# A change to a kernel

A Trainium2 kernel in Tile. Each change is traced through the code before it is run; then its result is given, and at the end why.

## The inputs

From the reference program:

~~~python
D_MODEL = 2048
BATCH = 1
SEQ = 512
DEPTH = 1
MEM_LEN = 256
EPS = 1e-6
NEG = -1e30
BIG = 1e30
NSA_HEADS = 8
NSA_KV_HEADS = 2
NSA_GROUP = NSA_HEADS // NSA_KV_HEADS
NSA_DK = 128
NSA_DV = 128
CMP_LEN = 32
CMP_STRIDE = 16
CMP_HIDDEN = 256
SEL_BLOCK = 64
SEL_TOP = 16
WINDOW = 512
NSA_QBLOCK = 64
GLA_HEADS = 4
GLA_DK = 128
GLA_DV = 256
GLA_GATE_RANK = 16
GLA_GATE_NORM = 16.0
GLA_CHUNK = 64
D_MIX = NSA_HEADS * NSA_DV + GLA_HEADS * GLA_DV
MEM_HEADS = 4
MEM_DH = 128
D_FF = -(-8 * D_MODEL // (3 * 256)) * 256
IN_SIZES = (
    NSA_HEADS * NSA_DK,
    NSA_KV_HEADS * NSA_DK, NSA_KV_HEADS * NSA_DV,
    NSA_KV_HEADS * NSA_DK, NSA_KV_HEADS * NSA_DV,
    NSA_KV_HEADS * NSA_DK, NSA_KV_HEADS * NSA_DV,
    3 * NSA_HEADS,
    GLA_HEADS * GLA_DK, GLA_HEADS * GLA_DK,
    GLA_HEADS * GLA_DV,
    GLA_GATE_RANK,
    GLA_HEADS * GLA_DV,
)
D_IN = sum(IN_SIZES)
kernel_name = 'hymba_nsa_gla_alibi_memory_block'
~~~

The reference program's inputs, by name, type and shape:

~~~text
x: float32 [1, 512, 2048]
mem: float32 [1, 256, 2048]
g_mix: float32 [1, 2048]
w_in: float32 [1, 2048, 5672]
b_nsa_gate: float32 [1, 24]
g_q: float32 [1, 128]
g_kc: float32 [1, 128]
g_ks: float32 [1, 128]
g_kw: float32 [1, 128]
pe_k: float32 [1, 32, 128]
pe_v: float32 [1, 32, 128]
w_ck1: float32 [1, 4096, 256]
w_ck2: float32 [1, 256, 128]
w_cv1: float32 [1, 4096, 256]
w_cv2: float32 [1, 256, 128]
g_nsa_out: float32 [1, 128]
w_gk2: float32 [1, 16, 512]
b_gk: float32 [1, 512]
g_gla_out: float32 [1, 256]
w_out: float32 [1, 2048, 2048]
g_cross: float32 [1, 2048]
g_mem: float32 [1, 2048]
w_cq: float32 [1, 2048, 512]
w_ck: float32 [1, 2048, 512]
w_cv: float32 [1, 2048, 512]
g_cq: float32 [1, 128]
g_ck: float32 [1, 128]
w_co: float32 [1, 512, 2048]
g_ffn: float32 [1, 2048]
w_gu: float32 [1, 2048, 11264]
w_down: float32 [1, 5632, 2048]
~~~

## The kernel

This version passes the check below. Parts that the changes do not touch are left out, as marked.

~~~python
import math
from contextlib import ExitStack
import numpy as np
import concourse.bass as bass
import concourse.tile as tile
from concourse import mybir
from concourse._compat import with_exitstack
F32 = mybir.dt.float32
F32R = mybir.dt.float32r
U32 = mybir.dt.uint32
AF = mybir.ActivationFunctionType
OP = mybir.AluOpType
# ... lines 13 to 16 left out
MEM = 256
NT = T // 128
# ... lines 19 to 28 left out
EPS = 1e-6
HEAD_SCALE = 128.0 ** -0.5
LEVELS = (64, 32, 16, 8, 4, 2, 1)
UM = {s: (n // 5, 256 * (n % 5)) for n, s in enumerate(LEVELS)}
UM[0] = 1, 512
POFF = (0, 128, 384, 768)
PTB = 1
MIX_ORDER = (0, 1, 4, 5, 2, 3, 8, 9, 10, 11, 12, 6, 13, 14, 15, 7)
IN_ORDER = (1, 2, 8, 3, 9, 4, 10, 5, 11, 6, 12, 7, 13)
TOFF = (0, 512, 896, 1152)
W_SUM, W_NORM, W_LEVEL = 3, 2, 2
FIRST_SUM, LAST_SUM = 70, 576
WARM = 18
X_AT = ("KV", (5, 6, 9, 8, 4, 11, 0, 3, 2, 7)), ("KS", (15, 12, 13, 14)), ("q1", (1,)), ("on", (10,))
OC = "M", "M", "on", "KV"
SV = {}
_n = 0
for _name, _w in (("g_mix", 16), ("g_cross", 16), ("g_mem", 16), ("g_ffn", 16), ("g_q", 1), ("g_kc", 1),
                  ("g_ks", 1), ("g_kw", 1), ("g_nsa", 1), ("g_gla", 2), ("b_gk", 4), ("g_cq", 1), ("g_ck", 1),
                  ("b_gate", 24), ("pe_k", 32), ("pe_v", 32), ("eps", 1), ("one", 1), ("valid", 4)):
    SV[_name] = (_n, _n + _w)
    _n += _w
NSV = _n
@with_exitstack
def hybrid_block(ctx: ExitStack, tc: tile.TileContext, x_t, mem_t, sv, cmat, umask, w_a, w_r67, w_v, w_vg, w_v3,
                 w_vsw, w_gk2, w_c1, w_c2, w_out, w_cq, w_ck, w_cv, w_co, w_gu, w_down, y_t):
    nc = tc.nc
    V, S, G, PE = nc.vector, nc.scalar, nc.gpsimd, nc.tensor
    const = ctx.enter_context(tc.tile_pool(name="const", bufs=1))
    held = ExitStack()
    pool_b = held.enter_context(tc.tile_pool(name="sbb", bufs=1))
    first = ExitStack()
    pool = first.enter_context(tc.tile_pool(name="sba", bufs=1, side="right"))
    LATE = {"X", "P", "PH", "PL", "Q", "n", "e", "st", "ss", "sm", "mn", "cf"}
    dram = ctx.enter_context(tc.tile_pool(name="dram", bufs=8, space=bass.MemoryType.DRAM))
    psp = ctx.enter_context(tc.tile_pool(name="ps", bufs=1, space=bass.MemoryType.PSUM))
    def sb(shape, tag, bufs, dt=F32):
        return (pool_b if tag in LATE else pool).tile(shape, dt, name=tag, tag=tag, bufs=bufs)
    def small(tag, bufs):
        return sb([128, 32], tag, bufs)
    def triple(tag):
        return small(tag, 2)[:, :3 * NT].rearrange("p (a i) -> p a i", i=NT)
    for tag, n, bufs in (("wh", 1024, 3), ("wl", 1024, 3), ("KS", 544, 4), ("w", 1024, 4)):
        sb([128, n], tag, bufs, F32R if tag in ("wh", "wl") else F32)
    ones_r = pool.tile([128, 128], F32R, name="ones_r")
    for tag, bufs in (("KV", 12), ("on", 3), ("q1", 2), ("rs", 1)):
        sb([128, 512], tag, bufs)
    cm = pool.tile([128, 640], F32, name="cm")
# ... lines 77 to 83 stand in the diff
    def row(tag, dt=F32):
        return sb([128, 512], tag, BUFS[tag], dt)
    last_mm = [None]
    def mm(*args, **kw):
        last_mm[0] = PE.matmul(*args, **kw)
    class Flows:
        def __init__(self):
            self.now, self.live, self.marks = 0, [], []
        def start(self, gen):
            f = [0, gen]
            self.live.append(f)
            self.step(f)
        def step(self, f):
            try:
                f[0] = self.now + next(f[1])
            except StopIteration:
                self.live.remove(f)
        def tick(self):
            self.now += 1
            while self.marks and self.marks[0][0] <= self.now:
                self.marks.pop(0)[1]()
            for f in list(self.live):
                if f[0] <= self.now:
                    self.step(f)
        def until(self, ready):
            while not ready():
                self.tick()
        def drain(self):
            self.until(lambda: not self.live)
    flows = Flows()
    td = [dram.tile([128, 2048], F32, name="td", tag="td", bufs=NK) for kp in range(NK)]
    def add_quarters(j, accumulate):
        dst = [td[i % NK][:, 1024 * (i // NK):1024 * (i // NK) + 1024] for i in (j, j - NK)]
        def go():
            if accumulate:
                i = G.dma_start(dst[0], dst[1] if j >= NK else w_down[1, j], accum_op=OP.add, max_dma_last_dim=2048)
            else:
                i = G.dma_start(dst[0], w_down[0 if j >= NK else 3, j % NK])
            tc.add_manual_dep(i.ins, last_mm[0].ins.name,
                              mybir.DependencyInfo(mybir.DependencyClass.Sync, mybir.DependencyReason.DATA),
                              reason="in its turn")
        return go
    gu0 = [dram.tile([128, 2048], F32, name="gu0", tag="gu0", bufs=KP) for kp in range(KP)]
    def add_block(kp, k):
        d = gu0[kp]
        def go():
            if k == 0:
                i = G.dma_start(d, w_gu[0, kp])
            else:
                dst, src = ((d[:, 512:1536], w_gu[0, kp, :, 1024:2048]), (d[:, 1536:2048], d[:, 512:1024]),
                            (d[:, 0:512], d[:, 1536:2048]))[k - 1]
                i = G.dma_start(dst, src, accum_op=OP.add, max_dma_last_dim=2048)
# ... lines 136 to 142 left out
    for n, (_, go) in enumerate(turns):
# ... lines 144 to 150 left out
    def split(hi, lo, src, gain=None):
        if gain is None:
            last_split[:] = S.copy(hi, src), V.tensor_sub(lo, src, hi)
        else:
            S.activation(hi, src, AF.Copy, scale=gain)
            V.scalar_tensor_tensor(lo, src, gain, hi, op0=OP.mult, op1=OP.subtract)
    def split_row(src, gain=None, tag="X"):
        pair = row(tag, F32R), row(tag, F32R)
        split(*pair, src, gain)
        return pair
    class Weights:
# ... lines 162 to 172 left out
        def fetch(self, p, i=None):
            a, cs = self.pieces(p)
            if p not in self.fetched:
                self.fetched[p] = sb([128, 1280], *self.raws[p]) if self.raws else sb([128, 1024], "w", 4)
            for c in cs if i is None else cs[i:i + 1]:
                nc.sync.dma_start(self.fetched[p][:, c], self.src[:, a + c.start:a + c.stop])
        def load(self):
# ... lines 180 to 183 left out
            hi, lo = sb([128, 1024], "wh", 3, F32R), sb([128, 1024], "wl", 3, F32R)
            for c in self.pieces(p)[1]:
                split(hi[:, c], lo[:, c], raw[:, c])
# ... lines 187 to 193 left out
    def mm3(ps, lhs, rhs, start, stop, again=False):
        mm(ps, lhs[0], rhs[0], start=start, stop=False, skip_group_check=again)
        mm(ps, lhs[0], rhs[1], start=False, stop=False, skip_group_check=again)
        mm(ps, lhs[1], rhs[0], start=False, stop=stop, skip_group_check=again)
    def part(pair, a, n):
        return pair[0][:, a:a + n], pair[1][:, a:a + n]
    def view(t, at, *dims):
        return bass.AP(tensor=t.tensor, offset=t.offset + at, ap=[list(t.ap[0])] + [list(d) for d in dims])
    def early(t, s):
        return view(t, 0, (2 * s, 128 // s), (256 + s, 2), (1, s))
    def late(t, s):
        return view(t, s, (2 * s, 128 // s), (256 - s, 2), (1, s))
    held_vecs = const.tile([128, 192], F32, name="vecs")
    vecs = held_vecs[:, :NSV]
    ident = const.tile([128, 128], F32, name="ident")
# ... lines 209 to 213 left out
    def vec(name, i=0, p=slice(0, 128)):
        a = SV[name][0] + i
        return vecs[p, a:a + 1]
    eps, one = vec("eps"), vec("one")
    ones = pool.tile([128, 64], F32, name="ones")
    G.memset(ones, 1.0)
    warm = bank("s")
    for i in range(WARM):
        mm(warm[:64, :64], ones, ones, start=True, stop=True)
    for a in (0, 64):
        S.copy(ones_r[:, a:a + 64], ones)
    gains = held_vecs[:, NSV:NSV + 2]
    V.tensor_scalar(gains[:, 0:1], vec("g_q"), -HEAD_SCALE, None, op0=OP.mult)
    V.tensor_scalar(gains[:, 1:2], vec("g_cq"), HEAD_SCALE, None, op0=OP.mult)
    g_q, g_cq = gains[:, 0:1], gains[:, 1:2]
    def inv_rms(dst, src, n, tmp):
        S.activation(dst, src, AF.Ln, bias=eps, scale=1.0 / n)
        S.activation(dst, dst, AF.Exp, scale=-0.5)
# ... lines 232 to 235 left out
    def column_sums(sq, cols=T, tag="n", ps="s", wait=1):
        hi, lo = row(tag, F32R)[:, :cols], row(tag, F32R)[:, :cols]
        split(hi, lo, sq)
        yield wait
        ps = bank(ps)[:, :cols]
        mm(ps, ones_r, hi, start=True, stop=False)
        mm(ps, ones_r, lo, start=False, stop=True)
        return ps
    def token_norm(ss, n, cols=T):
        rs = row("rs")[:, :cols]
        ps = yield from column_sums(ss, cols)
        inv_rms(rs, ps, n, row("n")[:, :cols])
        return rs
    def token_norm_col(ss, n, tiles, more=None):
        ps = bank("s")
        for i in range(tiles):
            if more is None:
                mm(ps[:, i:i + 1], ss[:, 128 * i:128 * i + 128], one, start=True, stop=True)
            else:
                for k, t in enumerate((ss, more)):
                    mm(ps[:, i:i + 1], view(t, 256 * (i // 2) + i % 2, (2, 128)), one, start=k == 0, stop=k == 1)
        rc = const.tile([128, 8], F32, name="rc", tag="rc", bufs=4)[:, :tiles]
        inv_rms(rc, ps[:, :tiles], n, const.tile([128, 32], F32, name="rt", tag="rt", bufs=1)[:, :tiles])
        return rc
    def head_norm(ps, rs, gain, dst, cols=T):
        q1 = row("q1")[:, :cols]
        if len(rs.shape) == 3:
            V.tensor_mul(q1.rearrange("p (a n) -> p a n", a=2), ps.rearrange("p (a n) -> p a n", a=2), rs)
        else:
            V.tensor_mul(q1, ps, rs)
        sq = row("n")[:, :cols]
        S.activation(sq, q1, AF.Square)
        pn = yield from column_sums(sq, cols, wait=W_SUM)
        r, t = row("n")[:, :cols], row("n")[:, :cols]
        inv_rms(r, pn, 128, t)
        if isinstance(dst, tuple):
            V.scalar_tensor_tensor(t, q1, gain, r, op0=OP.mult, op1=OP.mult)
            split(*dst, t)
        else:
            V.scalar_tensor_tensor(dst, q1, gain, r, op0=OP.mult, op1=OP.mult)
    def wide(dt=F32):
        return sb([128, 544], "KS", 4, dt)
    def project(w, src, cols=T, m=128):
        ps = bank("mm")
# ... lines 280 to 284 left out
    def natural(src, lhs, cols, n, before=None, after=None, tags=("mm", "mm", "o", "mm"), each=1):
# ... lines 286 to 301 left out
    def natural_end(acc, a, b, r, dst):
        out = []
        for i, t in enumerate(acc):
            d = dst(i)
            out.append(d)
            if isinstance(d, tuple):
                split(*d, t[:, a:b], r[:, i:i + 1])
            else:
                S.activation(d, t[:, a:b], AF.Copy, scale=r[:, i:i + 1])
# ... lines 311 to 314 left out
    def fetch_mem(kt):
        if kt % 2 == 0:
            mem_rows[kt] = row("st")
        c = MEM * (kt % 2)
        nc.sync.dma_start(mem_rows[kt - kt % 2][:, c:c + MEM], mem_t[:, MEM * kt:MEM * kt + MEM])
    def load_mem(kt):
        if kt not in mem_rows:
            mem_rows[kt] = row("st")
            nc.sync.dma_start(mem_rows[kt], mem_t[:, MEM * kt:MEM * kt + 512])
        t = mem_rows[kt]
        pair = row("X", F32R), row("X", F32R)
        for k in range(2):
            p = part(pair, MEM * k, MEM)
            split(*p, t[:, MEM * k:MEM * k + MEM], vec("g_mem", kt + k))
# ... lines 329 to 334 left out
                S.activation(ss, squares.pop(0), AF.Square)
            else:
                sq = row("n")
                S.activation(sq, squares.pop(0), AF.Square)
                V.tensor_add(ss, ss, sq)
        return ss
    mem = {"ss": None}
    def mem_squares():
        with behind(*last_split):
            mem["ss"] = add_squares(mem["ss"])
    def mem_lhs(kt, i):
        if kt == len(mg):
            load_mem(kt)
        return part(mg[kt], 128 * i, 128)
    memkv = {}
    def keep(t, tag, bufs):
        d = dram.tile([128, 512], F32, name=tag, tag=tag, bufs=bufs)
        G.dma_start(d, t)
        return d
    def spill(t):
        d = dram.tile([128, 512], F32, name="spill")
        G.dma_start(d, t)
        return d
    def mem_norm():
        s = mem["ss"][:, :MEM]
        V.tensor_add(s, s, mem["ss"][:, MEM:])
        yield 4
        mem["col"] = token_norm_col(s, D, 2)
    def mem_values(acc):
        while "col" not in mem:
            yield 1
        for i, t in enumerate(natural_end(acc, 0, 512, mem["col"], lambda i: row("Q"))):
            memkv["v", i] = spill(t)
    def mem_keys(acc):
        while "col" not in mem:
            yield 1
        r = mem["col"]
        kn = sb([128, 64], "kn", 1)
        ssq, sc, tmp = [kn[:, 8 * i:8 * i + 8] for i in range(3)]
        for i in range(2):
            sq = row("n")
            S.activation(sq, acc[i], AF.Square, scale=r[:, i:i + 1])
            V.reduce_sum(ssq[:, 4 * i:4 * i + 4], sq.rearrange("p (h d) -> p h d", d=128), axis=AX.X)
        inv_rms(sc, ssq, 128, tmp)
        rows = []
        for i in range(2):
            V.tensor_scalar(sc[:, 4 * i:4 * i + 4], sc[:, 4 * i:4 * i + 4], r[:, i:i + 1], None, op0=OP.mult)
            t = row("Q")
# ... lines 383 to 399 stand in the diff
        if kq:
            with tc.high_priority(offset=40):
                while len(mg) < 4 * kq + 4:
                    load_mem(len(mg))
        if kq % 2:
            wv, wk = [Weights(w[kq], 2048, ahead=0) for w in (w_cv, w_ck)]
        else:
            wv = Weights(w_cv[kq], 2048, ahead=0, raws=(("P", 2), ("P", 2)), step=1024 if kq else 512)
            wk = Weights(w_ck[kq], 2048, ahead=0, raws=(("PH", PTB), ("PL", PTB)), step=1024 if kq else 512)
        if kq:
            with tc.high_priority(offset=20):
                for n, w in enumerate((wv, wk, wv, wk)):
                    w.load()
                    if n == 1:
                        mem_squares()
        if kq == 3:
            flows.start(mem_norm())
        if kq == 0:
            for k in range(4):
                fetch_mem(k)
                for w in (wv, wk):
                    w.fetch(k // 2, k % 2)
        for k in range(4):
            kt = 4 * kq + k
            for i in range(2):
                mm3(acc_v[i], mem_lhs(kt, i), wv(512 * k, 512), start=kt == 0, stop=kt == KT - 1)
            flows.tick()
            for i in range(2):
                mm3(acc_k[i], mem_lhs(kt, i), wk(512 * k, 512), start=kt == 0, stop=kt == KT - 1)
            flows.tick()
    flows.start(mem_values(acc_v))
    flows.start(mem_keys(acc_k))
    nc.sync.dma_start(ident, cmat[:, 0:128])
    nc.sync.dma_start(cm, cmat[:, 128:768])
    xg = []
    ss = row("ss")
    def load_x(kt):
        xr = row("st")
        with tc.high_priority(offset=100):
            nc.sync.dma_start(xr, x_t[:, kt, :])
        xg.append(split_row(xr, vec("g_mix", kt)))
        if kt == 0:
            S.activation(ss, xr, AF.Square)
        else:
            sq = row("n")
            S.activation(sq, xr, AF.Square)
            V.tensor_add(ss, ss, sq)
# ... lines 447 to 451 left out
    def x_lhs(kt, i):
        return part(xg[kt], 128 * i, 128)
    norm = {}
    def x_norm():
        yield 8
        norm["row"] = yield from token_norm(ss, D)
# ... lines 458 to 466 left out
    S.copy(flip_r, flip)
    turned = [0]
    def turn_values(rows, tag):
        for i in (2, 3):
            yield 2
            ps, t = bank(tag), row("KV")
            for k in range(2):
                mm(ps, flip_r, rows[i][k], start=k == 0, stop=k == 1)
            S.copy(t, ps)
            rows[i] = t
        turned[0] += 1
    def value_row(i):
        return row("KV") if i < 2 else (row("Q", F32R), row("Q", F32R))
    def half(t, a):
        return part(t, a, 256) if isinstance(t, tuple) else t[:, a:a + 256]
    vl = [natural_end(acc, 0, 512, rc, value_row)]
    flows.start(turn_values(vl[0], "s"))
    um = [sb([128, 1280], tag, PTB).bitcast(U32) for tag in ("PH", "PL")]
# ... lines 485 to 490 left out
    def gate_logits(acc):
        S.copy(gk2, gkr)
        V.tensor_sub(gk2[64:96], gkr[64:96], gk2[64:96])
        al = row("q1").rearrange("p (i n) -> p i n", i=NT)
        G.memset(al, 0.0)
# ... lines 496 to 501 left out
        yield 2
        S.activation(gates, gates, AF.Exp, scale=-1.0)
        V.tensor_scalar(gates, gates, 1.0, None, op0=OP.add)
# ... lines 505 to 507 left out
        V.tensor_mul(gcmp, gcmp, vecs[:, va:va + NT][:, :, None].to_broadcast([128, NT, NH]))
        yield 2
        pg = bank("t")
        for i in range(NT):
            PE.transpose(pg[:96, 128 * i:128 * i + 128], al[:, i, :96], ident)
        S.copy(ga, pg[:96])
# ... lines 514 to 523 left out
    V.tensor_add(fold, ident[:, :64], ident[:, 64:])
    mix = [None] * KT
    glas = []
    def gla_head(h, qk):
        c, u = row("KV"), row("KV")
        while "ga" not in norm:
            yield 1
        pz = bank("s")
        mm(pz, gk2[:, 128 * h:128 * h + 128], ga, start=True, stop=True)
        b = vec("b_gk", h)
        t1 = row("n")
        S.activation(t1, pz, AF.Abs, bias=b)
        S.activation(t1, t1, AF.Exp, scale=-1.0)
        S.activation(t1, t1, AF.Ln, bias=one)
        la = row("q1")
        V.tensor_scalar(la, pz, b, 0.0, op0=OP.add, op1=OP.min)
        V.tensor_sub(la, la, t1)
        for j in range(0, T, 64):
            d = c[:, j:j + 64] if j < 256 else view(c, j // 128 * 128 + 127 - j % 128, (-1, 64))
# ... lines 543 to 545 left out
        V.tensor_copy(e64.rearrange("p (b n) -> p b n", b=2), view(c, 63, (193, 2), (64, 4)))
        V.tensor_sub(u.rearrange("p (n s) -> p n s", s=64), e64[:, :, None].to_broadcast([128, 8, 64]),
                     c.rearrange("p (n s) -> p n s", s=64))
        while len(qk) < 2:
            yield 1
        q, k = qk
        at = sb([128, 1280], "P", 2)
        G.memset(at[:, :512], 0.0)
        diag = at[:, :512].rearrange("p (j i) -> p j i", i=128)
        def place(s, ps):
            t, a = UM[s]
            if s == 0:
                m = um[t][:, a:a + 128][:, None, :].to_broadcast([128, NT, 128])
                V.copy_predicated(diag, m, ps.rearrange("p (j i) -> p j i", i=128))
                return
            if s <= 2:
                d = (s, 2), (2 * s, 128 // s), (1, s)
                V.copy_predicated(view(at, s, (256 - s, 2), *d[1:]), view(um[t], a, *d), view(ps, 0, *d))
# ... lines 564 to 566 left out
        yield 1
        ps = bank("s")
        for j in range(NT):
            b = slice(128 * j, 128 * j + 128)
            mm(ps[:, b], k[:, b], q[:, b], start=True, stop=True)
        place(0, ps)
        def prepare(s):
            ex = row("e")
            if s > 64:
                e4 = ex.rearrange("p (n t s) -> p n t s", t=2, s=s)
                if s == 128:
                    cv_, uv_ = late(c, 64), early(u, 64)
                    V.tensor_add(cv_, cv_, view(e64, 0, (2, 2), (5, 2), (0, 64)))
                    V.tensor_add(uv_, uv_, view(e64, 1, (2, 2), (3, 2), (0, 64)))
                    ev = e64.rearrange("p (n t) -> p n t", t=2)
                    V.tensor_add(e128, ev[:, :, 0], ev[:, :, 1])
                else:
# ... lines 584 to 586 left out
                    V.tensor_add(cv_, cv_, ev[:, :, 0:1].to_broadcast([128, 2, 128]))
                    V.tensor_add(uv_, uv_, ev[:, :, 1:2].to_broadcast([128, 2, 128]))
# ... lines 589 to 591 left out
            else:
                src = u, c
                signs = 1.0, 1.0
                if s < 64:
                    m = row("n")
                    d = (256, 2), (2 * s, 128 // s), (1, 2 * s)
                    V.tensor_sub(view(m, 0, *d), view(c, 0, *d), view(c, s - 1, (257, 2), (2 * s, 128 // s), (0, 2 * s)))
# ... lines 599 to 602 left out
            for (e, y, z), sign in zip(halves, signs):
                S.activation(e, y, AF.Exp, scale=sign / GATE_NORM)
# ... lines 605 to 607 left out
        def products(s, qk):
            ps = bank("s")
            if s == 256:
                mm(ps[:, 0:256], qk[:, 0:128], qk[:, 256:512], start=True, stop=True)
                mm(ps[:, 256:512], qk[:, 128:256], qk[:, 256:512], start=True, stop=True)
                S.copy(at[:, 640:1152], ps)
            elif s == 128:
                mm(ps[:, 0:128], qk[:, 0:128], qk[:, 128:256], start=True, stop=True)
                mm(ps[:, 128:256], qk[:, 256:384], qk[:, 384:512], start=True, stop=True)
                S.copy(at[:, 512:640], ps[:, 0:128])
                S.copy(at[:, 1152:1280], ps[:, 128:256])
            else:
                for a in (0, 128):
                    mm(ps[:, a:a + 128], qk[:, a:a + 128], qk[:, 256 + a:384 + a], start=True, stop=True)
                place(s, ps)
        before = None
        for s in LEVELS + (128, 256):
            ready = prepare(s)
            yield W_LEVEL + 2 * (s > 64)
# ... lines 627 to 630 left out
        yield W_LEVEL
        off = (512, 896, 1152)
        os = []
        for m in range(2):
            o = bank("t" if m else "o")
            col = 256 * (h % 2) + 128 * m
            for j in range(NT):
                v = vl[h // 2][j][:, col:col + 128]
                mm(o[:, 128 * j:128 * j + 128], v, at[:, 128 * j:128 * j + 128], start=j == 0, stop=j in (0, 3))
                if j < 3:
                    n = 128 * (3 - j)
                    mm(o[:, 128 * j + 128:512], v, at[:, off[j]:off[j] + n], start=j == 0, stop=False)
            os.append(o)
            yield 1
# ... lines 645 to 648 left out
        pn = yield from column_sums(sq, T, "on", "s", W_SUM)
        r = row("on")
        inv_rms(r, pn, 256, row("on"))
        for m in range(2):
            t = row("st")
            for d, a in ((t[:, :256], 0), (view(t, 383, (128, 2), (-1, 128)), 256)):
                f = (lambda x: x) if a == 0 else (lambda x: x.rearrange("p (j i) -> p j i", i=128))
                V.scalar_tensor_tensor(d, f(os[m][:, a:a + 256]), vec("g_gla", m), f(r[:, a:a + 256]), op0=OP.mult,
                                       op1=OP.mult)
            mix[8 + 2 * h + m] = spill(t)
    for h in range(GH):
        qk = []
        flows.start(gla_head(h, qk))
        for j, scale in ((2 * h, HEAD_SCALE), (2 * h + 1, 1.0)):
            ps, t = in_tile(j), row("Q")
            V.scalar_tensor_tensor(t[:, :256], ps[:, :256], scale, rs[:, :256], op0=OP.mult, op1=OP.mult)
            V.scalar_tensor_tensor(view(t, 383, (128, 2), (-1, 128)), ps[:, 256:].rearrange("p (j i) -> p j i", i=128),
                                   scale, rs[:, 256:].rearrange("p (j i) -> p j i", i=128), op0=OP.mult, op1=OP.mult)
            qk.append(t)
    def compress_blocks(us, pe, lu):
        blk = row("e").rearrange("p (l n) -> p l n", n=64)
        G.memset(blk, 0.0)
        a = SV[pe][0] + 8 * lu
        p8 = vecs[:, a:a + 8][:, :, None].to_broadcast([128, 8, 31])
        l0, n0 = 8 * (lu % 2), lu // 2
        for kv in range(2):
            src = us[kv].rearrange("p (n l) -> p l n", l=16)
            V.tensor_add(blk[:, :, 32 * kv:32 * kv + 31], src[:, l0:l0 + 8, n0:n0 + 31], p8)
        halves = []
        for a in range(0, 8, 4):
            t = row("Q", F32R)
            t4 = t.rearrange("p (l r n) -> p l r n", r=2, n=64)
            split(t4[:, :, 0], t4[:, :, 1], blk[:, a:a + 4])
            halves.append(t)
        return halves
    def compress_unit(acc, which, lu, halves):
        w = Weights(w_c1[which, lu], 2048)
        for l in range(8):
# ... lines 687 to 691 left out
            for i, m in enumerate((both, high) if first else (high, both)):
                mm(*m, start=first and i == 0, stop=last and i == 1)
            if l % 4 == 3:
                flows.tick()
    def compress_end(acc):
        a = row("q1")[:, :256]
        S.copy(a, acc[:, :256])
        yield 1
        pre = acc[:64, 256:]
        mm(pre, fold, a, start=True, stop=True)
        h1 = row("q1")[:64, :256]
        S.activation(h1, pre, AF.Exp, scale=-1.0)
        V.tensor_scalar(h1, h1, 1.0, None, op0=OP.add)
        V.reciprocal(h1, h1)
        V.tensor_mul(h1, pre, h1)
        yield 2
        pt = bank("t")
        for m in range(2):
            PE.transpose(pt[:, 64 * m:64 * m + 64], h1[:, 128 * m:128 * m + 128], ident[:64, :64])
        ht = sb([128, 2, 64], "ht", 1)
        V.tensor_copy(ht, pt[:, :128].rearrange("p (m n) -> p m n", n=64))
        yield 1
        return ht
    def short_rows(n):
        us = []
        for kv in range(2):
            ps = in_tile(n + kv)
# ... lines 719 to 726 left out
    def finish(gen, name):
        yield from gen
        done.add(name)
    def compressed_keys(acc):
        ht = yield from compress_end(acc)
        pk = bank("t")
        for m in range(2):
            mm(pk[:, :64], c2[:, 0, m, :], ht[:, m, :], start=m == 0, stop=m == 1)
        sk = sb([128, 64], "sk", 1)
        S.activation(sk, pk[:, :64], AF.Square)
        pn = yield from column_sums(sk, 64)
        rk = sb([128, 64], "rk", 1)
        inv_rms(rk, pn[:, :64], 128, sk)
        V.scalar_tensor_tensor(sk, pk[:, :64], vec("g_kc"), rk, op0=OP.mult, op1=OP.mult)
        for kv in range(2):
            split(*part(keys[0][kv], 0, 32), sk[:, 32 * kv:32 * kv + 32])
    def compressed_values(acc):
        ht = yield from compress_end(acc)
        h3 = row("q1")[:, :384].rearrange("p (m n) -> p m n", m=2)
        for m in range(2):
            V.tensor_copy(h3[:, m].rearrange("p (k r n) -> p k r n", k=2, r=3),
                          ht[:, m].rearrange("p (k n) -> p k n", k=2)[:, :, None, :].to_broadcast([128, 2, 3, 32]))
        yield 1
        pv = bank("t")
        for kv in range(2):
            for m in range(2):
                mm(pv[:96, 128 * kv:128 * kv + 128], h3[:, m, 96 * kv:96 * kv + 96], c2[:, 1, m, :],
                   start=m == 0, stop=m == 1)
        S.copy(vc, pv[:96, :256])
        V.tensor_sub(vc[32:64], pv[32:64, :256], vc[32:64])
    us = short_rows(8)
    acc = bank("t")
    for b in range(2):
        for kv in range(2):
            pair = compress_blocks(us, "pe_k", 2 * b + kv)
            ps = in_tile(12 + 2 * b + kv)
            keys[b][kv] = (row("KV", F32R), row("KV", F32R)) if b else (wide(F32R), wide(F32R))
            flows.start(finish(head_norm(ps, rs, vec(("g_ks", "g_kw")[b]), part(keys[b][kv], 0 if b else 32, T)),
                               ("k", b, kv)))
            compress_unit(acc, 0, 2 * b + kv, pair)
    flows.start(finish(compressed_keys(acc), "kc"))
    def nsa_head(h, ps):
        kv = h // 4
        slope = 2.0 ** -(h + 1)
        qn = row("Q", F32R), row("Q", F32R)
        split(*qn, ps, g_q)
        sq = row("n")
        S.activation(sq, ps, AF.Square)
        yield W_SUM
        pn = bank("s")
        for i in range(NT):
            mm(pn[:, i:i + 1], sq[:, 128 * i:128 * i + 128], one, start=True, stop=True)
        qs = triple("qs")
        sc, sl, neg = qs[:, 0], qs[:, 1], qs[:, 2]
        V.tensor_mul(neg, pn[:, :NT], rc2)
        inv_rms(sc, neg, 128, sl)
        V.tensor_mul(sc, sc, rc)
        V.reciprocal(sl, sc)
        V.tensor_scalar(sl, sl, slope, None, op0=OP.mult)
        V.tensor_scalar(neg, sc, -1.0, None, op0=OP.mult)
        yield W_NORM
        while not {"kc", ("k", 0, kv), ("k", 1, kv)} <= done or h and ("s", h - 1) not in done:
            yield 1
        sm = triple("sm")
        mn = triple("mn")
        cf = triple("cf")
# ... lines 793 to 810 stand in the diff
            for i in range(NT):
                n = 128 * (i + 1)
                pi = ps_[b][:, POFF[i]:POFF[i] + n]
                V.tensor_scalar(pi, pi, cf[:, 1 + b, i:i + 1], None, op0=OP.mult)
        for b in range(2):
            p = sb([128, 1280], "P", 2)
            ps_.append(p)
            for i in range(NT):
                n = 128 * (i + 1)
                pi = p[:, POFF[i]:POFF[i] + n]
                S.activation(pi, dist[:, 512 - n:], AF.Copy, scale=sl[:, i:i + 1])
                s = bank("s")
                q = part(qn, 128 * i, 128)
                c = 32 if b == 0 and i < 3 else 0
                mm3(s[:, :c + n], q, part(keys[b][kv], 0 if b or c else 32, c + n), start=True, stop=True)
                if c and i == 0:
                    mm3(s[:, 160:192], part(qn, 384, 128), part(keys[0][kv], 0, 32), start=True, stop=True)
                    visible(3, s[:, 160:192])
                if c:
                    visible(i, s[:, :32])
                s = s[:, c:c + n]
                m = mn[:, 1 + b, i:i + 1]
                V.tensor_tensor_reduce(pi, s, pi, scale=1.0, scalar=3e38, op0=OP.add, op1=OP.min, accum_out=m)
                V.tensor_mul(m, m, sc[:, i:i + 1])
                S.activation(pi, pi, AF.Exp, bias=m, scale=neg[:, i:i + 1], accum_out=sm[:, 1 + b, i:i + 1])
                yield 2 if h < NH - 1 else 1
            if b == 0:
                weigh_blocks()
            scale(b)
# ... lines 840 to 852 stand in the diff
                n = 128 * (NT - j)
                tp = bank("t")
                for i in range(j, NT):
                    PE.transpose(tp[:, 128 * (i - j):128 * (i - j) + 128],
                                 ps_[b][:, POFF[i] + 128 * j:POFF[i] + 128 * j + 128], ident)
                split(*part(pt, TOFF[j], n), tp[:, :n])
# ... lines 859 to 870 stand in the diff
                yield 2
            weigh(NT - 1)
        done.add(("a", h))
        t = row("st" if h < 4 else "M")
        S.copy(t, o)
        sq = row("on")
        S.activation(sq, t, AF.Square)
        pn = yield from column_sums(sq, T, "on", "t", W_SUM)
        r = row("on")
        inv_rms(r, pn, 128, row("on"))
        V.scalar_tensor_tensor(t, t, vec("g_nsa"), r, op0=OP.mult, op1=OP.mult)
        mix[h] = spill(t) if h < 4 else t
    us = short_rows(10)
    flows.start(nsa_head(0, in_tile(16)))
    acc_c = bank("t")
    pairs = []
    acc = natural(w_vsw, x_lhs, 512, NT, lambda kq: pairs.append(compress_blocks(us, "pe_v", kq)),
                  lambda kq: compress_unit(acc_c, 1, kq, pairs[kq]))
    vsw = natural_end(acc, 0, 512, rc, lambda i: (row("KV", F32R), row("KV", F32R)))
    flows.start(finish(compressed_values(acc_c), "vc"))
    def swish_gate(m, ps):
        t = row("st")
        G.dma_start(t, mix[8 + m])
        r1, e = row("q1"), row("st")
        V.tensor_mul(r1, ps, rs)
        S.activation(e, r1, AF.Exp, scale=-1.0)
        S.activation(e, e, AF.Ln, bias=one)
        S.activation(e, e, AF.Exp, scale=-1.0)
        V.tensor_mul(r1, r1, e)
        V.tensor_mul(t, t, r1)
        mix[8 + m] = spill(t) if m < 6 else t
    for n in IN_ORDER:
        ps = in_tile(16 + n)
        if n < NH:
            flows.start(nsa_head(n, ps))
        else:
            swish_gate(n - NH, ps)
    w = Weights(w_r67, 4096)
    ps = [bank("mm") for _ in range(2)]
    for kt in range(KT):
        for i in range(2):
            mm3(ps[i], w(256 * kt + 128 * i, 128), xg[kt], start=kt == 0, stop=kt == KT - 1)
        flows.tick()
    for i in range(2):
        swish_gate(6 + i, ps[i])
    flows.drain()
    for k in MIX_ORDER:
        if k < 4 or 8 <= k < 14:
            t = wide()[:, :T]
            G.dma_start(t, mix[k])
            mix[k] = t
    mixp = [split_row(mix[k]) for k in MIX_ORDER]
    xs = [None] * KT
    for tag, ms in X_AT:
        for m in ms:
            xs[m] = wide()[:, :T] if tag == "KS" else row(tag)
            nc.sync.dma_start(xs[m], x_t[:, m, :])
    ss = row("ss")
    x1g = []
    for m in range(KT):
        ps = project(Weights(w_out[m], 2048), mixp)
        if m == 4:
            ckt, cv = [row("st") for _ in range(2)], [row("st") for _ in range(2)]
            for i in range(2):
                G.dma_start(ckt[i], memkv["k", i])
# ... lines 936 to 943 stand in the diff
        if m == 0:
            S.activation(ss, xs[m], AF.Square)
        else:
            sq = row("n")
            S.activation(sq, xs[m], AF.Square)
            V.tensor_add(ss, ss, sq)
        x1g.append(split_row(xs[m], vec("g_cross", m)))
    oc = []
    rc = []
    def cross_norm(ss):
        yield 1
        r = token_norm_col(ss, D, NT)
        r2 = const.tile([128, 8], F32, name="rc", tag="rc", bufs=4)[:, :4]
        V.tensor_mul(r2, r, r)
        rc.extend((r, r2))
    def cross_head(h, ps):
        q = row("Q", F32R), row("Q", F32R)
        sq = row("n")
        S.activation(sq, ps, AF.Square)
        split(*q, ps, g_cq)
        yield 1 if h == 3 else 2
        pn = bank("t")
        for i in range(NT):
            mm(pn[:, i:i + 1], sq[:, 128 * i:128 * i + 128], one, start=True, stop=True)
        scores = [bank("s") for _ in range(2)]
        for a in range(2):
            for i in range(2):
                mm3(scores[a][:, MEM * i:MEM * i + MEM], part(q, 128 * (2 * a + i), 128), part(ckp, MEM * h, MEM),
                    start=True, stop=True)
        cf = triple("cf")
        sc, tmp, v = cf[:, 0], cf[:, 1], cf[:, 2]
        V.tensor_mul(v, pn[:, :NT], rc[1])
        inv_rms(sc, v, 128, tmp)
        V.tensor_mul(sc, sc, rc[0])
        sm, mn = triple("sm"), triple("mn")
        halves = []
        for a in range(2):
            s = scores[a]
            p = row("e")
            two = slice(2 * a, 2 * a + 2)
            V.tensor_reduce(mn[:, 0, two], s.rearrange("p (i n) -> p i n", i=2), axis=AX.X, op=OP.max, negate=True)
            V.tensor_mul(mn[:, 0, two], mn[:, 0, two], sc[:, two])
            for i in range(2):
                j = 2 * a + i
                S.activation(p[:, MEM * i:MEM * i + MEM], s[:, MEM * i:MEM * i + MEM], AF.Exp,
                             bias=mn[:, 0, j:j + 1], scale=sc[:, j:j + 1], accum_out=sm[:, 0, j:j + 1])
            V.reciprocal(mn[:, 1, two], sm[:, 0, two])
            for i in range(2):
                j = 2 * a + i
                pi = p[:, MEM * i:MEM * i + MEM]
                V.tensor_scalar(pi, pi, mn[:, 1, j:j + 1], None, op0=OP.mult)
            halves.append(p)
        yield 6 if h == 3 else 4
        pts = []
        for b in range(2):
            tp = bank("t")
            for i in range(NT):
                c = MEM * (i % 2) + 128 * b
                PE.transpose(tp[:, 128 * i:128 * i + 128], halves[i // 2][:, c:c + 128], ident)
            pt = sb([128, 1280], ("PH", "PL")[b], PTB, F32R)
            pts.append((pt[:, :512], pt[:, 512:1024]))
            split(*pts[b], tp)
        yield 2 if h == 3 else 1
        o = bank("o")
        for b in range(2):
            mm3(o, part(cvp[b], 128 * h, 128), pts[b], start=b == 0, stop=b == 1)
        pair = row(OC[h], F32R), row(OC[h], F32R)
        split(*pair, o)
# ... lines 1012 to 1018 left out
    sb([128, 24], "pad", 1)
    co = [Weights(w_co[c], 1024, ahead=60) for c in range(2)]
    ps4 = [bank("mm") for _ in range(3)]
# ... lines 1022 to 1033 left out
    def open_pool(names, **side):
        p = ctx.enter_context(tc.tile_pool(name="s" + names[0], bufs=1, reuse_waits="tile", **side))
# ... lines 1036 to 1038 left out
    def sb2(tag, dt=F32):
        return pools2[tag].tile([128, COLS2.get(tag, 512)], dt, name=tag, tag=tag, bufs=BUFS2[tag])
# ... lines 1041 to 1043 left out
    def split_cols(raw, a, n):
        hi, lo = sb1("qh", F32R), sb1("ql", F32R)
        split(hi[:, :n], lo[:, :n], raw[:, a:a + n])
# ... lines 1047 to 1050 left out
    ssd = [dram.tile([128, 512], F32, name="ss", tag="ss", bufs=2) for _ in range(2)]
    combos, x2d = [], []
    def begin_combos(m, x):
# ... lines 1054 to 1056 left out
        S.activation(view(both, 512 * (m % 2), (256, 2), (128, 2), (1, 128)), view(x, 0, (256, 2), (1, 2), (2, 128)),
                     AF.Copy, scale=vec("g_ffn", m))
        if m % 2:
# ... lines 1060 to 1062 left out
            split(*[t.rearrange("p (a c) -> p a c", a=2) for t in first], q)
    def sums(kp):
        def go():
# ... lines 1066 to 1073 left out
            split(*rest, t)
        return go
    def factor(kp, a, i):
        return part(combos[kp][a > 1], 256 * (0, 1, 3, 4, 0, 1, 2)[a] + 128 * i, 128)
# ... lines 1078 to 1080 left out
    def weights_a(kp):
        with tc.high_priority(offset=60):
            raw = sb([128, 1024], "w", 4)
            nc.sync.dma_start(raw[:, 0:512], w_gu[0, kp, :, 1536:2048])
            nc.sync.dma_start(raw[:, 512:1024], w_gu[0, kp, :, 0:512])
            hi, lo = sb([128, 1024], "wh", 3, F32R), sb([128, 1024], "wl", 3, F32R)
            split(hi, lo, raw)
        return part((hi, lo), 0, 512), part((hi, lo), 512, 512)
# ... lines 1089 to 1093 left out
    spare = [row("rs"), row("q1")]
    def square(m):
# ... lines 1096 to 1101 left out
        if m < 2:
            G.dma_start(ssd[m], sq)
        else:
            G.dma_start(ssd[m % 2], sq, accum_op=OP.add)
    for m in range(KT):
# ... lines 1107 to 1109 left out
        else:
            ps = bank("mm")
            co_part(ps, m, range(4))
        V.tensor_add(x, ps, x)
        if m % 4 == 0:
            x2d.append(dram.tile([128, 2048], F32, name="x2", tag="x2", bufs=4))
# ... lines 1116 to 1131 left out
    def weights_1(n, kp):
# ... lines 1133 to 1139 left out
        S.copy(kept[kp], raw[:, 1536:2048])
        b = split_cols(raw, 1024, 1024)
        return part(b, 512, 512), part(b, 0, 512), part(a, 0, 512), part(a, 512, 512)
    def weights_2(n, kp):
# ... lines 1144 to 1148 left out
        return part(a, 0, 512), part(b, 0, 512), part(a, 512, 512)
    def weights_b(kp):
# ... lines 1151 to 1154 left out
        return part(b, 0, 512), part(a, 0, 512), part(a, 512, 512)
    def weights_c(kp):
# ... lines 1157 to 1160 left out
        return part(a, 0, 512), part(a, 512, 512)
# ... lines 1162 to 1182 left out
    hd = [dram.tile([7 * 128, 512 * len(g)], F32, name="h", tag=f"h{g[0]}", bufs=1) for g in GRP]
    PIECE = 2, 3, 1, 0, 5, 4, 6
    def in_turn(dst, src):
        i = G.dma_start(dst, src)
# ... lines 1187 to 1196 left out
    def turn(h, n):
        t = None
        def begin():
            nonlocal t
            t = sb1("T2")
            for i, x in enumerate(quarters(h)):
                V.transpose(view(t, 1024 * (i < 2) + i % 2, (64, 2), (128, 8), (2, 32)), x)
# ... lines 1204 to 1212 left out
        for k, kp in enumerate(TURN_LAST if n == NB - 1 else TURN):
# ... lines 1214 to 1216 left out
    x2r = dram.tile([T, D], F32, name="x2r", tag="x2r", bufs=1)
    def turn_x2(i):
        g, c = i // 2, 256 * (i % 2)
        t = None
        def begin():
            nonlocal t
# ... lines 1223 to 1225 left out
        def go():
            nonlocal t
            x, t = t, sb2("HR")
            for k in range(2):
                V.transpose(view(t, 64 * k, (32, 2), (128, 8), (1, 32)), x[:, 512 * k:512 * k + 512])
# ... lines 1231 to 1236 left out
    def norm_2():
        nonlocal rc2
        ss = quarters(hs)[2:]
        for t, d in zip(ss, ssd):
            G.dma_start(t, d)
        with tc.issue_after(last_mm[0].ins):
            rc2 = token_norm_col(ss[0], D, NT, ss[1])
        n2 = const.tile([128, 8], F32, name="rc", tag="rc", bufs=4)[:, :NT]
# ... lines 1245 to 1247 left out
    for n in range(NB):
        if n == 0:
            hs = sb2("H")
            u, c11 = [sb2("C") for _ in range(2)], quarters(hs)[:2]
            def evict_unsummed():
                with tc.high_priority(offset=EVICT), behind(*last_split):
                    for i in range(2):
                        fa = S.copy(u[i], b1[i])
# ... lines 1256 to 1264 left out
            bu, b2, b3 = [bank("mm"), bank("mm")], [bank("mm"), bank("o")], []
# ... lines 1266 to 1268 left out
        else:
            b1 = c11 = [bank("mm"), bank("mm")]
# ... lines 1271 to 1274 left out
            b3 = [bank("mm"), bank("o")]
# ... lines 1276 to 1279 left out
        with tc.high_priority(offset=EVICT):
            for i in range(2):
                if n:
                    fa = S.copy(u[i], b1[i])
# ... lines 1284 to 1299 left out
        with tc.high_priority(offset=EVICT):
            for i in range(2):
                fa = S.activation(g1[i], c11[i], AF.Silu, scale=rc2[0][:, i:i + 1])
# ... lines 1303 to 1307 left out
        for i in range(2):
            S.activation(g2[i], g2[i], AF.Silu, scale=rc2[0][:, 2 + i:3 + i])
# ... lines 1310 to 1323 left out
    def fetch_h(i, r):
        g, n, tiles = tiles_of(i)
        if r < len(tiles):
            raws[i, r] = sb2("HR")
            for k, a in enumerate(tiles[r]):
# ... lines 1329 to 1334 left out
    def split_h(i, r):
        g, n, tiles = tiles_of(i)
        if r < len(tiles):
            hi, lo = sb2("PB", F32R), sb2("PB", F32R)
            b = n * len(tiles[r]) // 512
            with behind(last_mm[0]):
                split(*[view(t, 0, (64, 4 * b), (256 * b, 2), (1, 64)) for t in (hi, lo)],
                      view(raws[i, r], 0, (128, 4 * b), (64, 2), (1, 64)))
            for k, a in enumerate(tiles[r]):
# ... lines 1344 to 1356 left out
        with tc.high_priority(offset=AHEAD):
# ... lines 1358 to 1381 left out
    def down_product(step, r, kp, which):
# ... lines 1383 to 1385 left out
        for x in which:
            i, j = quad[x]
            mm3(banks[r][x], part(pair, c + 128 * i, 128), part(dw[step, kp][r], 512 * j, 512),
# ... lines 1389 to 1425 left out
    def COPY(t, _, b):
        S.copy(t, b)
    SETS = ("mm", "o", "t", "t"), ("s", "s", "mm", "mm")
# ... lines 1429 to 1433 left out
    for step, plan in enumerate(STEPS):
# ... lines 1435 to 1474 left out
        elif step == 2:
            u = quarters(sb2("H"))
            for x in range(4):
                S.copy(u[x], banks[0][x])
# ... lines 1479 to 1508 left out
def _pack(inputs):
# ... lines 1510 to 1535 left out
    for name in ("g_mix", "g_cross", "g_mem", "g_ffn", "g_q", "g_kc", "g_ks", "g_kw", "b_gk", "g_cq", "g_ck"):
# ... lines 1537 to 1556 left out
    return {
        "x_t": np.ascontiguousarray(a["x"][0].T.reshape(KT, 128, T).transpose(1, 0, 2)),
        "mem_t": np.ascontiguousarray(a["mem"][0].T.reshape(KT, 128, MEM).transpose(1, 0, 2)).reshape(128, KT * MEM),
# ... lines 1560 to 1569 left out
def kernel(**inputs):
# ... lines 1571 to 1574 left out
    args = [nc.dram_tensor(k, v.shape, mybir.dt.from_np(v.dtype), kind="ExternalInput").ap()
            for k, v in arrays.items()]
    args.append(nc.dram_tensor("out_0_dram", _OUT, F32, kind="ExternalOutput").ap())
# ... lines 1578 to 1582 left out
~~~

## The check

Each version is built for the chip and then run in the instruction-level simulator with its race detector on. The run must end, and the outputs must be finite and agree with the reference within bounds. A version can fail by a data race, a semaphore race, a deadlock, NaN or inf, wrong values, a read of memory that it has not written, or a refusal by the build. The simulator fills memory that was never written with NaN and refuses most reads of bytes that still belong to an earlier tile. Tile gives a tile its slot at its first write; tiles of one tag take their slots in the order in which the code first writes them, while other ready work may be reordered; a deadlock over slots is found when the kernel is built. The race detector takes semaphore waits and drains, with what follows from them, as order. Queue order serves between TensorE's matmuls and transposes, except in the row-tile case below; on another engine it does not order a compute instruction's write after an earlier compute instruction's read, whatever the distance. It also counts as data races, when nothing orders them, two engines on one PSUM bank and 32-partition quadrant, reads included; two matmuls from different row tiles of one tiling mode into one bank and quadrant; and two Pool instructions in which different Q7 cores both read or both write the same 16 partitions, the cores being counted from each operand's start partition. A wait on an engine's compute instruction covers its earlier compute instructions. Most reads of SBUF or PSUM bytes last written under another tensor's name are refused, padding included.

## Change 1, to the kernel above

~~~diff
--- before.py
+++ after.py
@@ -77,7 +77,7 @@
     vc = pool.tile([96, 256], F32R, name="vc")
     sb([128, NT, 32], "pc", 1)
     sb([128, 512], "M", 4)
-    sb([128, NT, 3, 32], "pc3", 1)
+    sb([128, 256], "pw", 1)
     def bank(tag):
         return psp.tile([128, 512], F32, name=tag, tag=tag, bufs={"mm": 3, "s": 2, "t": 2, "o": 1}[tag])
     BUFS = {"X": 32, "KV": 12, "M": 4, "Q": 4, "st": 6, "e": 2, "q1": 2, "n": 3, "on": 3, "rs": 1, "ss": 1}
@@ -383,17 +383,15 @@
             V.tensor_mul(t.rearrange("p (h d) -> p h d", d=128), acc[i].rearrange("p (h d) -> p h d", d=128),
                          sc[:, 4 * i:4 * i + 4, None].to_broadcast([128, 4, 128]))
             rows.append(t)
-        yield 8
-        for a in range(2):
-            tp = bank("t")
-            for h in range(2):
-                for i in range(2):
-                    c = MEM * h + 128 * i
-                    PE.transpose(tp[:, c:c + 128], rows[i][:, 256 * a + 128 * h:256 * a + 128 * h + 128], ident)
-            ck = row("Q")
-            S.activation(ck, tp, AF.Copy, scale=vec("g_ck"))
-            memkv["k", a] = spill(ck)
-            yield 1
+        yield 2
+        for i, t in enumerate(rows):
+            z = row("Q")
+            V.transpose(view(z, 0, (32, 4), (128, 4), (1, 32)), t)
+            d = memkv["k", i] = dram.tile([128, 512], F32, name="ck", tag="ck", bufs=2)
+            for a in range(4):
+                G.dma_start(d[:, 128 * a:128 * a + 128].rearrange("(c s) x -> s c x", s=32),
+                            z[32 * a:32 * a + 32].rearrange("s (c x) -> s c x", x=128))
+            yield 2
     acc_v = [bank("mm"), bank("o")]
     acc_k = [bank("t"), bank("t")]
     for kq in range(4):
@@ -793,18 +791,27 @@
         def coefficients(b):
             V.reciprocal(cf[:, b, :], sm[:, b, :])
             V.tensor_mul(cf[:, b, :], cf[:, b, :], gates[:, :, 3 * h + b])
-        pc, pc3 = sb([128, NT, 32], "pc", 1), sb([128, NT, 3, 32], "pc3", 1)
+        pc, pw = sb([128, NT, 32], "pc", 1), sb([128, 256], "pw", 1)
+        blocks = None
         def visible(i, s):
             V.scalar_tensor_tensor(pc[:, i], cdist[:, 32 * i:32 * i + 32], sl[:, i:i + 1], s, op0=OP.mult, op1=OP.add)
         def weigh_blocks():
+            nonlocal blocks
             V.tensor_reduce(mn[:, 0, :], pc, axis=AX.X, op=OP.min)
             V.tensor_sub(pc, mn[:, 0, :][:, :, None].to_broadcast([128, NT, 32]), pc)
             V.tensor_mul(pc, pc, sc[:, :, None].to_broadcast([128, NT, 32]))
             S.activation(pc, pc, AF.Exp)
             V.reduce_sum(sm[:, 0, :], pc, axis=AX.X)
             coefficients(0)
-            V.tensor_mul(pc3, pc[:, :, None, :].to_broadcast([128, NT, 3, 32]),
-                         cf[:, 0, :][:, :, None, None].to_broadcast([128, NT, 3, 32]))
+            V.tensor_mul(pw[:, :128].rearrange("p (i n) -> p i n", n=32), pc,
+                         cf[:, 0, :][:, :, None].to_broadcast([128, NT, 32]))
+            V.transpose(pw[:, 128:], pw[:, :128])
+            d = dram.tile([128, 128], F32, name="pw", tag="pw", bufs=2)
+            G.dma_start(d, pw[:, 128:])
+            blocks = row("e")[:96]
+            for c in range(3):
+                G.dma_start(blocks[32 * c:32 * c + 32].rearrange("n (a x) -> n a x", x=128),
+                            d.rearrange("(a n) x -> n a x", n=32))
         ps_ = []
         def scale(b):
             coefficients(1 + b)
@@ -840,13 +847,14 @@
         done.add(("s", h))
         while "vc" not in done or h and ("a", h - 1) not in done:
             yield 1
-        pct = bank("t")
-        for i in range(NT):
-            PE.transpose(pct[:96, 128 * i:128 * i + 128], pc3[:, i].rearrange("p r n -> p (r n)"), ident)
-        pcs = row("e", F32R)[:96]
-        S.copy(pcs, pct[:96])
-        V.tensor_sub(pcs[64:], pct[64:96], pcs[64:])
         o = None
+        def weigh_compressed():
+            pcs = row("e", F32R)[:96]
+            new, old = [[view(t[a:], 0, *dims) for a in (0, 64)] for t, dims in
+                        ((pcs, ((32, 4), (128, 4), (1, 32))), (blocks, ((128, 4), (32, 4), (1, 32))))]
+            S.copy(new[0], old[0])
+            V.tensor_sub(new[1], old[1], new[1])
+            mm(o, vc[:, 128 * kv:128 * kv + 128], pcs, start=False, stop=False)
         for b in range(2):
             pt = sb([128, 1280], "PH", PTB, F32R), sb([128, 1280], "PL", PTB, F32R)
             def turn(j):
@@ -859,12 +867,13 @@
             def weigh(j):
                 n = 128 * (NT - j)
                 mm3(o[:, 128 * j:], part(vsw[j], 256 * b + 128 * kv, 128), part(pt, TOFF[j], n),
-                    start=False, stop=b == 1 and j == NT - 1)
+                    start=b == 0 and j == 0, stop=b == 1 and j == NT - 1)
             turn(0)
             yield 2
             if b == 0:
                 o = bank("o")
-                mm(o, vc[:, 128 * kv:128 * kv + 128], pcs, start=True, stop=False)
+            else:
+                weigh_compressed()
             for j in range(1, NT):
                 turn(j)
                 weigh(j - 1)
@@ -936,8 +945,11 @@
                 G.dma_start(cv[i], memkv["v", i])
         if m == 8:
             ckp = sb([128, 1280], "P", 2, F32R), sb([128, 1280], "P", 2, F32R)
-            for a in range(2):
-                split(*part(ckp, 512 * a, 512), ckt[a])
+            for i in range(2):
+                z = row("e")
+                S.activation(view(z, 0, (32, 4), (128, 4), (1, 32)), view(ckt[i], 0, (128, 4), (32, 4), (1, 32)),
+                             AF.Copy, scale=vec("g_ck"))
+                split(*[view(t, 128 * i, (256, 4), (1, 128)) for t in ckp], z.rearrange("p (h n) -> p h n", n=128))
         if m == 9:
             cvp = [split_row(t, tag="st") for t in cv]
         V.tensor_add(xs[m], ps, xs[m])
~~~

### Trace

1. The hunks in order.
 - Pool set-up: `pc3` (384 floats) becomes `pw`, `[128, 256]`, one buffer.
 - `mem_keys`: the PE transposes and `bank("t")` go. `V.transpose` into a `Q` row and four DMAs per tile into DRAM tile `ck` (bufs 2) replace them.
 - `weigh_blocks`: weights go to `pw`, a DVE transpose, DRAM tile `pw` (bufs 2), then three DMAs into `blocks = row("e")[:96]`.
 - Weighting phase: `pct` goes. `weigh_compressed` takes `pcs = row("e", F32R)[:96]`, and its matmul is no longer the one that starts `o`.
 - `weigh`: start is now `b == 0 and j == 0`.
 - `m == 8`: keys are reordered through `row("e")` into `ckp`.

2. Do the memory keys keep their places? `V.transpose(view(z, 0, (32, 4), (128, 4), (1, 32)), t)` takes input block 4h+c, which holds head h, dims 32c..32c+31. It lands at offset 32h+128c, so z[32q+s, 128c+32h+x] = t[32q+x, 128h+32c+s]. The DMA for quadrant q puts z[32q+s, 128c+y] at d[32c+s, 128q+y]. Row 32c+s is the dim, and column 128q+32h+x names token 32q+x of head h. For q=3, c=2, s=5, h=1, x=7: row 69, column 423. All 128x512 elements are written by four DMAs of 32 partitions each, with partitions taken from dim 0 only. The Trainium skill's SBUF page requires this of compute operands, and its DMA page says the same of SBUF-side patterns.

3. At `m == 8` the input (128,4),(32,4),(1,32) walks (q,h,x) and the output walks 32q+128h+x, which gives head-major rows. `view(t, 128 * i, (256, 4), (1, 128))` places head h of tile i at 256h+128i. The reader takes `part(ckp, MEM * h, MEM)`, which is the same 256h start. `g_ck` is now applied per partition, and the partition is the dim. This closes on those indices.

4. `Q` rows in `mem_keys`: four slots. `mem_values` takes two, `mem_keys` two, then z twice. The two value rows are freed by their spills, so z finds slots. The full z row is written before its DMAs. Closed.

5. Are the compressed weights right? `pw[:, :128]` holds w[token 128i+p, n] at column 32i+n. Transposed: pw[32q+n, 128+32i+x] = w[128i+32q+x, n]. The load gives blocks[32c+n, 128q+32i+x]. The views map 128q+32i+x to 32q+128i+x, so pcs column 128i+32q+x is the token. Rows 64..95 get w minus the rounded w, as `V.tensor_sub(new[1], old[1], new[1])` says. Both SBUF inputs start at partition 64, one quadrant, so the hang rule on the skill's VectorE page is not met. Values are right.

6. Accumulation: `weigh(0)` with b=0 writes `o[:, 0:]`, n=512, with start=True on its first matmul only. Every column's bit is set there. `weigh_compressed` at b=1 adds with start=False to bits already set, which fits the `has_written` rule on the skill's PSUM page. The last stop is at b=1, j=3. Closed.

7. `pw` with one buffer: its last reader is the DMA into d, which waits on nothing of a later head. Closed.

8. Slots of `e`: `"e": 2`. Formerly the row of a head was taken and consumed at the start of weighting. Now `blocks(h)` lives from `weigh_blocks` until `weigh_compressed`, where a second `e` row is needed while `blocks(h)` is still being read. Can `blocks(h+1)` come between? Head h+1 waits on `("s", h - 1) not in done`, which in its own numbering is ("s", h), and that is set before head h's weighting. So the two phases overlap by design.

9. Ticks, with head h setting ("s", h) at T and head h+1 already polling with `yield 1`. Head h+1 stands later in `self.live`, so it passes in the same tick.
 - Head h: T `turn(0)`, yield 2; T+2 `o`, j=1; T+4 j=2; T+6 j=3; T+8 `weigh(3)`, then b=1 `turn(0)`, yield 2; T+10 `weigh_compressed`.
 - Head h+1: T i=0; T+2 i=1; T+4 i=2; T+6 i=3; T+8 `weigh_blocks`, which creates `blocks(h+1)`.
 So the `e` order is blocks(h), blocks(h+1), pcs(h).

10. Is a head really polling then? `IN_ORDER` begins 1, 2, so heads 1 and 2 start one projection apart. Head 1 started at 0 begins its scores at 3+2=5 and sets "s" at 5+8+8=21, head 0 being past its own by then. Its pcs comes at 31 if ("a", 0) is done. Head 2, P ticks later, reaches `weigh_blocks` at max(P+5, 21)+8. That is before 31 for any P under 18. `project` is partly left out; a tick per K tile would make P=16, which gives 29. A smaller P also gives 29. A wait for ("a", 0) would only push pcs(1) later. The count of P is the one thing not printed.

11. Consequence: blocks(1) has one slot and blocks(2) the other, since first writes of a tag follow code order. The first write of pcs(1) is `S.copy(new[0], old[0])`, which needs a third. blocks(1) is released only after that copy and the `tensor_sub` that follows it. blocks(2) is released only after head 2's `weigh_compressed`. That waits in code for `("a", 1)` and comes after pcs(1). Neither slot can be freed, so it is a cycle.

12. Other users of `e`: `compress_blocks` for `pe_v` beside blocks(0) uses one slot at a time and frees it after its splits. At `m == 8` no head is live after `flows.drain()`. No further fault there.

13. Weighing: layouts, accumulation and operands close. The two-slot `e` tag does not hold three rows whose lifetimes cross, and the slot cycle is met when the kernel is built, before any value exists. The residual doubt is the tick count of a projection. The forecast is a deadlock over slots of `e`.

Verdict before the run: it deadlocks (chance of passing: 11 in 100).

### Result

The version deadlocked.

~~~text
DeadlockException: Deadlock detected!
Tile KV_7050 (needed by I-7051, InstDMACopy from kernel.py::936) is waiting for a slot of tag 'KV' (without tag= or offset=, a tile's tag is its name) of pool 'sba' (bufs=12); all of that tag's slots are held by KV_3264, KV_3265, KV_3389, KV_3390, KV_4206, KV_4207, KV_4210, KV_4211, KV_4214, KV_4215, KV_4218, KV_4219.
Tile KS_6966 (needed by I-6967, InstDMACopy from kernel.py::929) is waiting for a slot of tag 'KS' (without tag= or offset=, a tile's tag is its name) of pool 'sba' (bufs=4); all of that tag's slots are held by KS_2967, KS_2968, KS_3139, KS_3140.
Tile e_4959 (needed by I-4960, InstTensorCopy from kernel.py::855) is waiting for a slot of tag 'e' (without tag= or offset=, a tile's tag is its name) of pool 'sbb' (bufs=2); all of that tag's slots are held by e_4591, e_4928.
Tile PH_5091 (needed by I-5098, InstTensorCopy from kernel.py::153) is waiting for a slot of tag 'PH' (without tag= or offset=, a tile's tag is its name) of pool 'sbb' (bufs=1); all of that tag's slots are held by PH_4908.
Tile P_5105 (needed by I-5106, InstActivation from kernel.py::828) is waiting for a slot of tag 'P' (without tag= or offset=, a tile's tag is its name) of pool 'sbb' (bufs=2); all of that tag's slots are held by P_4754, P_4938.
Tile s_5205 (needed by I-5206, InstMatmult from kernel.py::88) is waiting for a slot of tag 's' (without tag= or offset=, a tile's tag is its name) of pool 'ps' (bufs=2); all of that tag's slots are held by s_5107, s_5142.
Tile Q_5535 (needed by I-5537, InstActivation from kernel.py::155) is waiting for a slot of tag 'Q' (without tag= or offset=, a tile's tag is its name) of pool 'sbb' (bufs=4); all of that tag's slots are held by Q_4806, Q_4807, Q_5170, Q_5171.
Tile mm_6105 (needed by I-6106, InstMatmult from kernel.py::88) is waiting for a slot of tag 'mm' (without tag= or offset=, a tile's tag is its name) of pool 'ps' (bufs=3); all of that tag's slots are held by mm_5375, mm_5740, mm_5918.
[cut]
~~~

## Trying a fix

Steps 8 to 11 found it. `e_4959`, first written by the copy at line 855, is `pcs` of one head. `e_4591` is its `blocks`, `e_4928` the next head's. The load must move behind the `("a", h - 1)` wait; the DRAM tile bridges the phases.

~~~diff
--- before.py
+++ after.py
@@ -793,9 +793,9 @@
             V.tensor_mul(cf[:, b, :], cf[:, b, :], gates[:, :, 3 * h + b])
         pc, pw = sb([128, NT, 32], "pc", 1), sb([128, 256], "pw", 1)
-        blocks = None
+        packed = None
         def visible(i, s):
             V.scalar_tensor_tensor(pc[:, i], cdist[:, 32 * i:32 * i + 32], sl[:, i:i + 1], s, op0=OP.mult, op1=OP.add)
         def weigh_blocks():
-            nonlocal blocks
+            nonlocal packed
             V.tensor_reduce(mn[:, 0, :], pc, axis=AX.X, op=OP.min)
             V.tensor_sub(pc, mn[:, 0, :][:, :, None].to_broadcast([128, NT, 32]), pc)
@@ -807,10 +807,6 @@
                          cf[:, 0, :][:, :, None].to_broadcast([128, NT, 32]))
             V.transpose(pw[:, 128:], pw[:, :128])
-            d = dram.tile([128, 128], F32, name="pw", tag="pw", bufs=2)
-            G.dma_start(d, pw[:, 128:])
-            blocks = row("e")[:96]
-            for c in range(3):
-                G.dma_start(blocks[32 * c:32 * c + 32].rearrange("n (a x) -> n a x", x=128),
-                            d.rearrange("(a n) x -> n a x", n=32))
+            packed = dram.tile([128, 128], F32, name="pw", tag="pw", bufs=2)
+            G.dma_start(packed, pw[:, 128:])
         ps_ = []
         def scale(b):
@@ -849,4 +845,8 @@
             yield 1
         o = None
+        blocks = row("e")[:96]
+        for c in range(3):
+            G.dma_start(blocks[32 * c:32 * c + 32].rearrange("n (a x) -> n a x", x=128),
+                        packed.rearrange("(a n) x -> n a x", n=32))
         def weigh_compressed():
             pcs = row("e", F32R)[:96]
~~~

Only one head weighs at a time, so its `blocks` and `pcs` fill the two `e` slots, and the last reads of both come in code before the next head's load. No SBUF is added. The DRAM tile now lives longer. Its reload depends on no later head. A fault in values or a race that the build's stop hid, for instance in the memory keys, is the main doubt. Chance of passing: 80 in 100.

The patched version passed the check.

The pass confirms that moving the load ends the slot cycle; the patched version was not run on a chip. It cures the fault for the check and keeps the DRAM route, but gives up issuing the load of `blocks` in the scoring phase. "The load must move" is too strong: any repair that ends the crossing on `e` would do. That `e_4591` and `e_4928` are `blocks` rows is read from code order, as the message names no head.

## Why change 1 failed

The deciding rule comes from the check, with the release used in step 11: a tile takes its slot at its first write, the first writes of one tag follow code order, and the slot is released only after the tile's last use, so a row already held cannot give way to one asked for later. Before the change the weights waited in `pc3`, and a head took its one `e` row, for `pcs`, only after the `("a", h - 1)` wait.

On a chip. The build stops while the instructions are being ordered, so no program exists and nothing reaches a chip.

The trace in hindsight. Steps 8, 9 and 11 decided it, and they hold: +8 is four yields of 2 to `weigh_blocks`, +10 is five to `weigh_compressed`. Step 10 rested on a left-out part of `project` ("a tick per K tile would make P=16"). Its sums 21, 29 and 31 hold, and the result settles that the crossing occurs, though not for which heads. Step 12 skips `ex = row("e")` in `gla_head` and `p = row("e")` in `cross_head`, an omission that changes nothing here. The patched version keeps the DRAM layouts, the transposes and the moved `start`, so its pass supports the closures in steps 2 to 7.

To carry over. When a change makes a rotating row outlive a wait between interleaved generators, list the first writes of its tag in code order across two consecutive generators and count the rows alive when the consumer asks for another of the same tag.
